# A change to a kernel

A Trainium2 kernel in raw Bass. Each change is traced through the code before it is run; then its result is given, and at the end why.

## The inputs

From the reference program:

~~~python
D_MODEL = 2048
BATCH = 1
SEQ = 256
DEPTH = 1
DN_HEADS = 8
DN_DK = 128
DN_DV = 128
CONV_W = 4
RET_HEADS = 8
RET_DK = 64
RET_DV = 128
CHUNK = 64
ROPE_BASE = 10000.0
N_KEYS = 128
N_EXPERTS = N_KEYS * N_KEYS
PK_HEADS = 8
PK_DQ = 256
PK_TOPK = 16
TOK_BLOCK = 128
PLE_DIM = 256
EPS = 1e-6
DN_QK = DN_HEADS * DN_DK
DN_V = DN_HEADS * DN_DV
CONV_CH = 2 * DN_QK + DN_V
RET_QK = RET_HEADS * RET_DK
RET_V = RET_HEADS * RET_DV
D_MIX = DN_V + RET_V
SPLIT_SIZES = (CONV_CH, DN_V, DN_HEADS, DN_HEADS, RET_QK, RET_QK, RET_V, RET_V)
IN_COLS = CONV_CH + DN_V + 2 * DN_HEADS + 2 * RET_QK + 2 * RET_V
kernel_name = "hybrid_deltanet_retention_peer_block"
_drawn_inputs = setup_inputs
def setup_inputs(seed: int = 0) -> dict:
    key = jax.random.key(seed)
    ks = jax.random.split(key, 24)
    f32 = jnp.float32
    def nrm(k, shape, scale):
        return jax.random.normal(k, shape, f32) * scale
    def gain(k, shape):
        return 1.0 + 0.02 * jax.random.normal(k, shape, f32)
    L = DEPTH
    x = nrm(ks[0], (BATCH, SEQ, D_MODEL), 1.0)
    p = nrm(ks[1], (L, BATCH, SEQ, PLE_DIM), 1.0)
    positions = (jax.random.randint(ks[2], (BATCH, 1), 0, 1024, dtype=jnp.int32)
                 + jnp.arange(SEQ, dtype=jnp.int32)[None, :])
    norm_mix = gain(ks[3], (L, D_MODEL))
    w_in = nrm(ks[4], (L, D_MODEL, IN_COLS), D_MODEL ** -0.5)
    conv_w = nrm(ks[5], (L, CONV_CH, CONV_W), CONV_W ** -0.5)
    a_log = jnp.log(jax.random.uniform(ks[6], (L, DN_HEADS), f32, 1.0, 16.0))
    dt = jnp.exp(jax.random.uniform(ks[7], (L, DN_HEADS), f32, math.log(1e-3), math.log(1e-1)))
    dt_bias = dt + jnp.log(-jnp.expm1(-dt))
    dn_norm = gain(ks[8], (L, DN_DV))
    ret_gn_w = gain(ks[9], (L, RET_V))
    ret_gn_b = nrm(ks[10], (L, RET_V), 0.02)
    w_out = nrm(ks[11], (L, D_MIX, D_MODEL), D_MIX ** -0.5)
    norm_ffn = gain(ks[12], (L, D_MODEL))
    w_pq = nrm(ks[13], (L, D_MODEL, PK_HEADS * PK_DQ), D_MODEL ** -0.5)
    sub_keys = nrm(ks[14], (L, PK_HEADS, 2, N_KEYS, PK_DQ // 2), (PK_DQ // 2) ** -0.5)
    expert_u = nrm(ks[15], (L, N_EXPERTS, D_MODEL), D_MODEL ** -0.5)
    expert_v = nrm(ks[16], (L, N_EXPERTS, D_MODEL), PK_HEADS ** -0.5)
    norm_ple = gain(ks[17], (L, D_MODEL))
    w_ple_gate = nrm(ks[18], (L, D_MODEL, D_MODEL), D_MODEL ** -0.5)
    w_ple_proj = nrm(ks[19], (L, PLE_DIM, D_MODEL), PLE_DIM ** -0.5)
    norm_final = gain(ks[20], (D_MODEL,))
    return {"x": x, "p": p, "positions": positions, "norm_mix": norm_mix, "w_in": w_in,
            "conv_w": conv_w, "a_log": a_log, "dt_bias": dt_bias, "dn_norm": dn_norm,
            "ret_gn_w": ret_gn_w, "ret_gn_b": ret_gn_b, "w_out": w_out, "norm_ffn": norm_ffn,
            "w_pq": w_pq, "sub_keys": sub_keys, "expert_u": expert_u, "expert_v": expert_v,
            "norm_ple": norm_ple, "w_ple_gate": w_ple_gate, "w_ple_proj": w_ple_proj,
            "norm_final": norm_final}
def setup_inputs(seed=0):
    import zlib
    import numpy as np
    out = dict(_drawn_inputs(seed))
    spreads = {}
    factors = {'dn_norm': 11.183,
     'ret_gn_w': 11.174,
     'ret_gn_b': 11.436,
     'norm_ffn': 7.489,
     'norm_ple': 64.0,
     'norm_final': 8.27}
    for name, (base, spread) in spreads.items():
        noise = np.random.default_rng([zlib.crc32(name.encode()), seed]).standard_normal(out[name].shape)
        drawn = base * np.exp(spread * noise) if base else spread * noise
        out[name] = __import__('jax').numpy.asarray(drawn.astype(out[name].dtype))
    for name, factor in factors.items():
        out[name] = (out[name] * factor).astype(out[name].dtype)
    return out
~~~

## The kernel

This version passes the check below. Parts that the changes do not touch are left out, as marked.

~~~python
from contextlib import ExitStack
import numpy as np
import concourse.bass as bass
from concourse import mybir
F32 = mybir.dt.float32
F32R = mybir.dt.float32r
BF16 = mybir.dt.bfloat16
I32 = mybir.dt.int32
U32 = mybir.dt.uint32
ALU = mybir.AluOpType
ACT = mybir.ActivationFunctionType
AX_X = mybir.AxisListType.X
ds = bass.ds
P = 128
SEQ = 256
# ... lines 16 to 21 left out
CONV_CH = 3 * DN_HEADS * DK
CONV_W = 4
N_KEYS = 128
PK_HEADS = 8
TOPK = 16
# ... lines 27 to 29 left out
MASKED = -1e30
LOWEST = -3.0e38
UNIT_TILES = 12
WEIGH_UNITS = 2
WEIGHINGS = TB * PK_HEADS // WEIGH_UNITS
GATE_TILES = 4
WEIGH_TILES = WEIGH_UNITS * UNIT_TILES + GATE_TILES
WEIGH_ROUNDS = WEIGH_TILES // 4
LAST_WEIGH = WEIGH_TILES * (WEIGHINGS - 1) + GATE_TILES
SPREAD = 512
G_CHUNKS = 4
G_BLOCKS = N_KEYS // G_CHUNKS
TWO_PI = 6.283185307179586
TWO_PI_PARTS = (6.28125, 0.001934051513671875, 1.2556659146142806e-06)
PI_BELOW = 3.1415925
ROUNDER = 12582912.0
LEVELS = 7
SECOND_ORDER = ((0, 4, 4), (4, 8, -4), (8, G_BLOCKS, 0))
SQUARE_LEVELS = 4
U_BANK = 6
TILE = 1024
RAW = 4
SPLIT = 2
CONV_CHUNKS = CONV_CH // P
RQK_CHUNKS = 2 * RET_HEADS * RET_DK // P
IN_CHUNKS = CONV_CHUNKS + RQK_CHUNKS
ROW_GROUPS = 6
T_ROW = 2 * IN_CHUNKS
FEW = 32
MANY = SEQ - FEW
FEW_GROUPS = P // FEW
FEW_STEPS = PK_HEADS * TOPK // FEW_GROUPS
# ... lines 62 to 67 stand in the diff
PQ_CHUNKS = PK_HEADS * 2
T_U = T_PQ + 2 * PQ_CHUNKS
CHUNKS = N_KEYS
T_V = T_U + 2 * CHUNKS
T_PLE = T_V + 2 * CHUNKS
T_GATE = T_PLE + 4
T_END = T_GATE + 8 * D // 512
TAKEN_OUT = IN_CHUNKS + ROW_GROUPS + D // 512
TAKEN_H0 = TAKEN_OUT + PQ_CHUNKS + TB
TAKEN_H = TAKEN_H0 + TB
TAKEN_PLE = TAKEN_H + 4
C_IDENT, C_IOTA, C_INVF = 0, 128, 256
C_TOKEN = 257
C_KEEP = 259
C_LEVEL = 0
C_NEGA = C_LEVEL + LEVELS * P
C_NEGD = C_NEGA + P
C_RETD = C_NEGD + P
C_MIX = C_RETD + RET_HEADS * 3 * P
def shape_consts():
    i = np.arange(P)
    keep = np.zeros((P, C_KEEP), np.float32)
    keep[:, C_IDENT:C_IDENT + P] = np.eye(P)
    keep[:, C_IOTA:C_IOTA + P] = i[None, :]
    half = np.arange(HALF, dtype=np.float32)
    inv_freq = np.float32(10000.0) ** (-half / np.float32(HALF))
    keep[:, C_INVF] = inv_freq[i % HALF]
    keep[:, C_TOKEN:C_TOKEN + TB] = i[:, None] + P * np.arange(TB)[None, :]
    mix = np.zeros((P, C_MIX), np.float32)
    for level in range(LEVELS):
        a, b = i[:, None] >> level, i[None, :] >> level
        mix[:, C_LEVEL + level * P:C_LEVEL + (level + 1) * P] = (a == b + 1) & (b % 2 == 0)
# ... lines 100 to 109 left out
def build(nc, x, w_in_cols, w_in_rows, w_ab, w_out, w_pq, expert_u, u_table, v_table, w_gate, w_ple, p_t,
          positions, norm_ffn, keep_c, mix_c, norm_cols, conv_cols, sub_keys_t, ab_cols, dn_norm, ret_gn_w,
          ret_gn_b, norm_final, out, h_spill, gate_map, few_ids, few_gates, few_scales):
    with ExitStack() as ctx:
# ... lines 114 to 117 left out
        arena = sb("arena", [P, CHUNKS * SEQ])
# ... lines 119 to 123 left out
        pre = sb("pre", [P, 2, MANY])
        stage = sb("stage", [P, 2, 2 * SEQ], F32R)
        few_index = sb("few_index", [P, 2, FEW_STEPS], U32)
        few_gate = sb("few_gate", [P, FEW_STEPS])
        few_act = sb("few_act", [P, FEW_STEPS])
        keep = sb("keep", [P, C_KEEP])
        ncol = sb("ncol", [P, 3, DC])
        gate_in_sb = sb("gate_in_sb", [P, 2, G_CHUNKS * SEQ])
# ... lines 132 to 139 left out
        small = gate_in_sb[:].rearrange("p a b -> p (a b)")
# ... lines 141 to 143 left out
        place = small[:, 1280:1536].bitcast(U32).rearrange("p (u r) -> p u r", u=16)
        gates_out = small[:, 1536:1792].rearrange("p (u r) -> p u r", u=16)
        zeros = stage[:, 1, :].bitcast(F32)
        ids = small[:, 0:2 * P].bitcast(U32).rearrange("p (q u r) -> p q u r", q=2, u=PK_HEADS)
        stages = [stage[:, 0, 0:2 * MANY], stage[:, 1, 0:2 * MANY], act_pair[:, 0, 0:2 * MANY], act_pair[:, 1, 0:2 * MANY]]
        def region(start, *shape):
            n = int(np.prod(shape))
            v = arena[:, start:start + n]
            if len(shape) == 1:
                return v
            names = "abcd"[:len(shape)]
            return v.rearrange("p (" + " ".join(names) + ") -> p " + " ".join(names),
                               **dict(zip(names[1:], shape[1:])))
        xh = region(0, TB, D)
        xn = region(4096, TB, D)
        qkv = region(8192, 24, SEQ)
        rqk = region(14336, 8, SEQ)
        rows = region(16384, ROW_GROUPS, TB, 512)
        conv_in = region(0, 2, SEQ)
        conv_y = region(22528, 2, SEQ)
        squares = region(22528, 512)
        roots = region(23552, 512)
        ab_w = region(23040, DC, 64)
        conv_w = region(24064, CONV_CHUNKS * CONV_W)
        pos_i = region(24160, SEQ).bitcast(I32)
        mixc = region(24448, C_MIX)
        mixed = region(28672, TB, D)
        weights_landed = [sem(f"weights_landed{i}") for i in range(RAW)]
        hi_ready, lo_ready = sem("hi_ready"), sem("lo_ready")
        hi_used, lo_used = sem("hi_used"), sem("lo_used")
        held = {e: sem(f"held_{e}") for e in ("act", "dve", "pool")}
        x_landed, keep_landed, conv_landed, consts_landed = ([sem(f"x_landed{b}") for b in range(TB)], sem("keep_landed"),
# ... lines 176 to 185 stand in the diff
        def load_tile(sp, n, slot, src, first=False):
            if not first:
                sp.wait_ge(lo_ready, n - RAW + 1)
            sp.dma_start(raw[:, slot, :], src).then_inc(weights_landed[slot], 16)
        def round_tile(act, n, slot, use, turn, first=False):
            act.wait_ge(weights_landed[slot], 16 * turn + 16)
            if not first:
                act.wait_ge(hi_used, n - SPLIT + 1)
                act.wait_ge(lo_ready, n - SPLIT + 1)
            act.activation(hi[:, use, :], raw[:, slot, :], ACT.Copy).then_inc(hi_ready, 1)
        def rest_tile(dve, n, slot, use, first=False):
            dve.wait_ge(hi_ready, n + 1)
            if not first:
                dve.wait_ge(lo_used, n - SPLIT + 1)
            dve.tensor_tensor(lo[:, use, :], raw[:, slot, :], hi[:, use, :].bitcast(F32),
                              ALU.subtract).then_inc(lo_ready, 1)
        def tile_at(base, i, per, k):
            assert base % RAW == 0 and per % RAW == 0
            return (base + k + per * i, (base + k) % RAW, (base + k) % SPLIT,
                    (base + k) // RAW + (per // RAW) * i)
        def pair_tile(pe, n, use, k, out_ap, turn=None, tokens=SEQ):
            def first_tokens(x):
                return x if tokens == SEQ else x.rearrange("p (h t) -> p h t", h=2)[:, :, 0:tokens]
            pe.wait_ge(hi_ready, n + 1)
            for d8 in range(8):
                d = 8 * k + d8
                if turn is not None:
                    wait_turned(pe, turn, d, 1)
                mm = pe.matmul(first_tokens(out_ap), hi[:, use, d8 * P:(d8 + 1) * P], first_tokens(act_pair[:, d, :]),
                               start=(d == 0), stop=False)
            mm.then_inc(hi_used, 1)
            pe.wait_ge(lo_ready, n + 1)
# ... lines 218 to 296 left out
        def act_turn(act, turn, w, half=None):
# ... lines 298 to 302 left out
        def dve_turn(dve, turn, w, half=None):
# ... lines 304 to 382 left out
        experts = region(0, CHUNKS, MANY)
        few_part = keep[:, C_IOTA:C_IOTA + 2 * FEW_STEPS]
        x_few, few_rows = region(CHUNKS * MANY, D), region(CHUNKS * SEQ - D, D)
        few_sum = x_few
        few_slots = [few_rows[:, 0:TILE], few_rows[:, TILE:D], region(4608, TILE), region(4608 + TILE, TILE)]
        v_cols = [small[:, 0:8 * MANY].rearrange("p (b t) -> p b t", b=8), region(CHUNKS * MANY - 2048, 8, MANY)]
# ... lines 389 to 399 left out
        map_landed, gated = [sem(f"map_landed{b}") for b in range(2)], sem("gated")
# ... lines 401 to 409 left out
        few_rows_in, x_few_ready, few_landed = sem("few_rows_in"), sem("x_few_ready"), [sem(f"few_landed{b}") for b in range(FEW_SLOTS)]
        few_done, few_pre, few_gelu = sem("few_done"), sem("few_pre"), sem("few_gelu")
# ... lines 412 to 435 left out
        def rotate(eng, at, x):
            x1, x2 = rqk[:, 2 * at:2 * at + 2], rqk[:, 2 * at + 2:2 * at + 4]
            sin_b, cos_b = (t.unsqueeze(1).broadcast_to([P, 2, SEQ]) for t in (sin_t, cos_t))
            t1, t2 = rot_tmp[:, at], rot_tmp[:, at + 1]
# ... lines 440 to 443 left out
            return eng.tensor_tensor(rot[:, at + x], t1, t2, ALU.add if x else ALU.subtract)
# ... lines 445 to 456 left out
        def _(sp):
# ... lines 458 to 464 left out
            def stream(base, source, start, stop):
                with sp.Fori(start, stop) as i:
                    for k in range(RAW):
                        n, slot, _, _ = tile_at(base, i, RAW, k)
                        load_tile(sp, n, slot, source[ds(i * RAW + k, 1)].rearrange("a p f -> (a p) f"))
# ... lines 470 to 472 left out
            sp.dma_start(gate_map.rearrange("(p a f) o -> p a (f o)", p=P, f=SPREAD),
                         zeros.unsqueeze(1).broadcast_to([P, CHUNKS * MANY // SPREAD, SPREAD])).then_inc(map_cleared, 16)
            stream(T_OUT, w_out, 0, (T_PQ - T_OUT) // RAW)
            stream(T_PQ, w_pq, 0, (T_U - T_PQ) // RAW)
            stream(T_U, expert_u, 0, (T_V - T_U) // RAW)
            map_blocks = gate_map.rearrange("(p j f) o -> j p (f o)", p=P, f=G_CHUNKS * MANY)
            def load_map(j, buf):
                sp.dma_start(gate_in_sb[:, buf, 0:G_CHUNKS * MANY], map_blocks[ds(j, 1)].rearrange("a p f -> (a p) f")
                             ).then_inc(map_landed[buf], 16)
            v_tiles = v_table.rearrange("(p c) (h f) -> h c p f", c=CHUNKS, h=2)
            def value_block(j, half=0, moved=0):
                for k in range(RAW):
                    n, slot, _, _ = tile_at(T_V + CHUNKS * half, j, RAW, k)
                    load_tile(sp, n, slot, v_tiles[half][ds((j + moved) * RAW + k, 1)].rearrange("a p f -> (a p) f"))
# ... lines 487 to 491 left out
            with sp.Fori(0, G_BLOCKS // 2 - 1) as m:
                for buf in range(2):
                    value_block(2 * m + buf)
                    sp.wait_ge(gated, 2 * m + buf + 1)
# ... lines 496 to 498 left out
            for start, stop, moved in SECOND_ORDER:
                with sp.Fori(start, stop) as m:
# ... lines 501 to 508 left out
        def _(act):
# ... lines 510 to 519 left out
            def silu_chunk(c, parity):
                hold(act, "act", convolved, c + 1)
                act.activation(qkv[:, ds(c, 1), :], conv_y[:, parity:parity + 1, :], ACT.Silu).then_inc(silu_done, 1)
# ... lines 523 to 532 left out
            with act.Fori(1, CONV_CHUNKS // 4) as i:
# ... lines 534 to 541 left out
            with act.Fori(CONV_CHUNKS // 4, CONV_CHUNKS // 2) as i:
# ... lines 543 to 546 left out
            with act.Fori(CONV_CHUNKS // 2 + 1, AB_ROUND + 1) as i:
# ... lines 548 to 550 left out
            with act.Fori(AB_ROUND + 1, IN_CHUNKS // 2) as i:
# ... lines 552 to 569 left out
            with act.Fori(0, 8) as p:
                for k in range(4):
                    round_tile(act, *tile_at(T_ROW + 16, p, 4, k))
                    if k == 0:
                        act.activation(squares, qkv2[:, ds(p, 1), :].rearrange("p a n -> p (a n)"),
# ... lines 575 to 612 left out
            with act.Fori(2, LEVELS) as level:
# ... lines 614 to 666 left out
            for i in range(1, PQ_CHUNKS // 2):
                for k in range(4):
                    round_tile(act, *tile_at(T_PQ, i, 4, k))
                    if k == 1 and i >= 3 and i % 2 == 1:
                        copy_scores(i // 2 - 1)
            act.wait_ge(h_spilled, 16)
            act.sem_inc(expert_bank, 2)
            def gelu_chunk(c, parity):
                hold(act, "act", pre_ready, c + 1)
                act.activation(experts[:, ds(c, 1), :], pre[:, parity:parity + 1, :], ACT.Gelu).then_inc(expert_bank, 1)
            def expert_round(i, first=False):
                for c in range(2):
                    for k in range(2):
                        round_tile(act, *tile_at(T_U, i, 4, 2 * c + k))
                    if not first:
                        gelu_chunk(2 * i + c - 2, c)
                    elif c == 0:
                        copy_scores(3)
            expert_round(0, first=True)
            for w in range(WEIGHINGS):
                units = slice(WEIGH_UNITS * w, WEIGH_UNITS * (w + 1))
                act.wait_ge(gates_in, w + 1)
                act.activation(gates3[:, units], gates3[:, units], ACT.Exp).then_inc(gates_exp, 1)
                if w > 0:
                    expert_round(WEIGH_ROUNDS * w)
                if w < WEIGHINGS - 1:
                    with act.Fori(WEIGH_ROUNDS * w + 1, WEIGH_ROUNDS * (w + 1)) as i:
                        expert_round(i)
            FEW_ROUND = LAST_WEIGH // 4 + 2
            with act.Fori(LAST_WEIGH // 4, FEW_ROUND) as i:
                expert_round(i)
            act.wait_ge(ids_ready, 1)
# ... lines 699 to 705 stand in the diff
                return x.rearrange("(g s) n -> g s n", g=FEW_GROUPS)
            for g in range(FEW_GROUPS):
                at = slice(g * FEW, (g + 1) * FEW)
                picks = slice(g * FEW_STEPS, (g + 1) * FEW_STEPS)
                act.dma_start(few_index[at], few_ids.rearrange("s q h r -> s q (h r)")[:, :, picks]).then_inc(few_read, 16)
                act.dma_start(few_gate[at], few_gates.rearrange("s h r -> s (h r)")[:, picks]).then_inc(few_read, 16)
# ... lines 712 to 718 stand in the diff
                    hold(act, "act", lo_used, T_V + v - 3)
                act.activation(stages[c][:, 0:MANY].unsqueeze(1), experts[:, ds(4 * r + c, 1), :],
                               ACT.Copy).then_inc(stage_hi_ready, 1)
            def value_round(half, i, here, following, first=False):
                for c in range(4):
                    v = CHUNKS * half + 4 * i + c
                    round_tile(act, T_V + v, c % RAW, c % SPLIT, T_V // RAW + CHUNKS // RAW * half + i)
                    if first and c < 2:
                        gelu_chunk(CHUNKS - 2 + c, c)
                    if c < 4 - AHEAD:
                        stage_chunk(v + AHEAD, here, c + AHEAD)
                    elif following is not None:
                        if half == 0 and c == 4 - AHEAD and i is not G_BLOCKS - 1:
                            hold(act, "act", gated, i + 2)
                        stage_chunk(v + AHEAD, following, c + AHEAD - 4)
            act.wait_ge(gated, 1)
            for c in range(AHEAD):
                stage_chunk(c, 0, c, first=True)
            value_round(0, 0, 0, 1, first=True)
# ... lines 738 to 748 stand in the diff
            with act.Fori(8, CHUNKS // 8) as i:
                value_round(1, i, i, i + 1)
            act.wait_ge(stage_lo_ready, CHUNKS + CHUNKS // 2)
            act.dma_start(xh, h_spill.rearrange("(b p) d -> p b d", p=P)).then_inc(h_back, 16)
            act.dma_start(p_rows, p_t).then_inc(p_landed, 16)
            with act.Fori(CHUNKS // 8, G_BLOCKS - 1) as i:
                value_round(1, i, i, i + 1)
            act.wait_ge(p_landed, 16)
            act.activation(act_hi[:, 8:10, :], p_rows, ACT.Copy).then_inc(p_hi_ready, 1)
            value_round(1, G_BLOCKS - 1, G_BLOCKS - 1, None)
            warm_root(act)
            act.wait_ge(stage_lo_ready, 2 * CHUNKS)
            act.dma_start(final_w, norm_final.partition_broadcast(P)).then_inc(final_landed, 16)
            for k in range(2):
                round_tile(act, *tile_at(T_PLE, 0, 4, k))
            for tb in range(TB):
                act.wait_ge(taken, TAKEN_H0 - TB + tb + 1)
                square(act, xh, tb, 0, 2)
            round_tile(act, *tile_at(T_PLE, 0, 4, 2))
            for tb in range(TB):
                act.wait_ge(taken, TAKEN_H - TB + tb + 1)
                square(act, xh, tb, 1, 2)
            act_turn(act, 3, 2, half=0)
            round_tile(act, *tile_at(T_PLE, 0, 4, 3))
            act_root(act, 2)
            round_tile(act, *tile_at(T_GATE, 0, 4, 0))
            act_turn(act, 3, 2, half=1)
            round_tile(act, *tile_at(T_GATE, 0, 4, 1))
            act.wait_ge(gate_scale_ready, 1)
            def sigmoid_group(g, parity):
                act.wait_ge(lo_used, T_GATE + 8 * g + 8)
# ... lines 780 to 793 left out
        def _(dve):
# ... lines 795 to 799 left out
            for k in range(2):
                rest_tile(dve, *tile_at(0, 0, 4, k)[:3], first=True)
            dve_turn(dve, 0, 0)
            dve.wait_ge(conv_landed, 16)
            def convolve(c, parity):
# ... lines 805 to 810 left out
                dve.tensor_scalar(y, src, conv_w[:, ds(4 * c + 3, 1)], None, ALU.mult)
                for s in range(1, CONV_W):
                    dve.drain()
                    e = dve.scalar_tensor_tensor(y[:, s:], src[:, 0:SEQ - s], conv_w[:, ds(4 * c + 3 - s, 1)],
                                                 y[:, s:], ALU.mult, ALU.add)
                e.then_inc(convolved, 1)
            def take_rqk(c, parity):
                dve.wait_ge(lo_used, 2 * c + 2)
                dve.tensor_reduce(rqk[:, ds(c - CONV_CHUNKS, 1), :], both_halves(parity).unsqueeze(1), AX_X,
                                  ALU.add).then_inc(taken, 1)
            def chunk_round(base, i, after, skip=0):
                for c in range(2):
                    for k in range(2)[skip * (1 - c):]:
                        rest_tile(dve, *tile_at(base, i, 4, 2 * c + k)[:3], first=start_of_stream(base, i, c))
# ... lines 825 to 827 left out
            with dve.Fori(2, CONV_CHUNKS // 2) as i:
# ... lines 829 to 835 left out
            with dve.Fori(CONV_CHUNKS // 2 + 1, AB_ROUND + 1) as i:
                chunk_round(0, i, lambda i, c: take_rqk(2 * i + c - 1, 1 - c))
            ab_rest(1)
            with dve.Fori(AB_ROUND + 1, IN_CHUNKS // 2) as i:
                chunk_round(0, i, lambda i, c: take_rqk(2 * i + c - 1, 1 - c))
            def take_rows(g, parity):
                dve.wait_ge(lo_used, T_ROW + 8 * g + 8)
                dve.tensor_scalar(rows[:, ds(g, 1)].rearrange("p a b c -> p (a b) c"),
                                  ps[:, 2 - 2 * parity:4 - 2 * parity, :], 1.0, None, ALU.mult).then_inc(taken, 1)
            def group_round(base, i, take, first=False, skip=0, between={}):
                for g in range(2):
                    for k in range(8):
                        if 8 * g + k >= skip:
                            rest_tile(dve, *tile_at(base, i, 16, 8 * g + k)[:3])
# ... lines 850 to 946 left out
            def mask_blocks(level, g):
                mask = level_mask[:, level:level + 1] if isinstance(level, int) else level_mask[:, ds(level, 1)]
# ... lines 949 to 969 left out
            def ret_finish(tb, step):
# ... lines 971 to 977 left out
                elif step == 1:
                    dve.tensor_tensor(r, r, mixed[:, 0, 0:1024], ALU.mult)
                elif step == 2:
# ... lines 981 to 1060 left out
            for k in range(2):
                rest_tile(dve, *tile_at(T_OUT, 0, 4, k)[:3])
            dve_turn(dve, 1, None)
            def take_out(g, parity):
                dve.wait_ge(lo_used, T_OUT + 8 * g + 8)
                dve.tensor_tensor(xh[:, :, ds(512 * g, 512)], ps[:, 2 - 2 * parity:4 - 2 * parity, :],
                                  xn[:, :, ds(512 * g, 512)], ALU.add).then_inc(taken, 1)
            dve.wait_ge(x_again, 16)
            group_round(T_OUT, 0, take_out, first=True, skip=2)
            with dve.Fori(1, 2) as i:
# ... lines 1071 to 1073 left out
            rest_tile(dve, *tile_at(T_PQ, 0, 4, 0)[:3])
            dve_norm(dve, 1, 4, TB + 8)
            dve.sem_inc(few_scaled, 1)
            rest_tile(dve, *tile_at(T_PQ, 0, 4, 1)[:3])
            dve_turn(dve, 2, 1)
            def take_query(c, parity):
                dve.wait_ge(lo_used, T_PQ + 2 * c + 2)
                dve.tensor_reduce(query_t[:, ds(c, 1), :], both_halves(parity).unsqueeze(1), AX_X, ALU.add).then_inc(taken, 1)
            chunk_round(T_PQ, 0, lambda i, c: c and take_query(0, 0), skip=2)
            with dve.Fori(1, PQ_CHUNKS // 4) as i:
                chunk_round(T_PQ, i, lambda i, c: take_query(2 * i + c - 1, 1 - c))
            def take_pre(c, parity):
                dve.wait_ge(lo_used, T_U + 2 * c + 2)
                dve.wait_ge(expert_bank, c + 1)
                dve.tensor_reduce(pre[:, parity, :], both_halves(U_BANK + parity)[:, 0:MANY, :], AX_X,
                                  ALU.add).then_inc(pre_ready, 1)
            def expert_tile(w, u, k):
                before = LAST_WEIGH - WEIGH_TILES * (WEIGHINGS - w)
                rest_tile(dve, *tile_at(T_U + before, u, UNIT_TILES, k)[:3])
                if k % 2 == 1:
                    take_pre(before // 2 + UNIT_TILES // 2 * u + (k - 3) // 2, (k - 3) // 2 % 2)
            def choose(unit, tile):
# ... lines 1096 to 1112 left out
                    dve.tensor_copy(key_in, scores[:, ds(unit, 1)].rearrange("p a k n -> p (a k) n"))
# ... lines 1114 to 1127 left out
                    dve.tensor_copy(best_all[:, ds(unit, 1), :], best.unsqueeze(1))
# ... lines 1129 to 1146 left out
                    for k in range(2):
                        dve.tensor_reduce(picks_all[:, k, ds(unit, 1), :], picked[:, k], AX_X, ALU.add)
                    dve.drain()
                    tile(11)
            def plain(start, stop):
                with dve.Fori(start // 2, stop // 2) as i:
                    for k in range(4):
                        rest_tile(dve, *tile_at(T_U, i, 4, k)[:3])
                        if k % 2 == 1:
                            take_pre(2 * i + (k - 3) // 2, (k - 3) // 2 % 2)
            def weigh(w):
# ... lines 1158 to 1161 left out
                for tb in range(TB):
                    dve.tensor_scalar(place_f[:, tb::TB], picks_all[:, 1, units][:, tb::TB], float(MANY),
                                      keep[:, C_TOKEN + tb:C_TOKEN + tb + 1], ALU.mult, ALU.add)
                dve.drain()
                dve.scalar_tensor_tensor(place_f, picks_all[:, 0, units], float(N_KEYS * MANY), place_f, ALU.mult, ALU.add)
                dve.drain()
                dve.tensor_copy(place[:, units], place_f)
                if w == 0:
                    for k in range(1, 4):
                        rest_tile(dve, *tile_at(T_U, 0, 4, k)[:3])
                    take_pre(0, 0)
                else:
                    plain(first, first + GATE_TILES // 2)
                dve.wait_ge(gates_exp, w + 1)
                dve.tensor_reduce(gate_sum[:, 0:WEIGH_UNITS], gates3[:, units], AX_X, ALU.add)
                dve.drain()
                dve.reciprocal(gate_sum[:, 0:WEIGH_UNITS], gate_sum[:, 0:WEIGH_UNITS])
                dve.drain()
                dve.tensor_tensor(gates_out[:, units], gates3[:, units],
                                  gate_sum[:, 0:WEIGH_UNITS].unsqueeze(2).broadcast_to([P, WEIGH_UNITS, TOPK]), ALU.mult)
                dve.drain().then_inc(gates_ready, 1)
            def query_tile(u, k):
                n = PQ_CHUNKS + UNIT_TILES * 2 // 3 * u + 2 * (k // 3) + k % 3
                if k % 3 < 2:
                    rest_tile(dve, *tile_at(T_PQ, 0, 4, n)[:3])
                    if n % 2 == 1:
                        take_query(n // 2 - 1, (n // 2 - 1) % 2)
            dve.wait_ge(scores_ready, TB)
            for u in range(WEIGH_UNITS):
                choose(u, lambda k: query_tile(u, k))
            rest_tile(dve, *tile_at(T_U, 0, 4, 0)[:3])
            take_query(PQ_CHUNKS - 1, 1)
            weigh(0)
            dve.wait_ge(scores_ready, 8)
            for w in range(1, WEIGHINGS):
                with dve.Fori(0, WEIGH_UNITS) as u:
                    choose(WEIGH_UNITS * w + u, lambda k: expert_tile(w, u, k))
                weigh(w)
            few_picks = picks_all.rearrange("p k (h b) r -> p k h b r", b=TB)[:, :, :, TB - 1, :]
            dve.scalar_tensor_tensor(ids_f[:, 0], few_picks[:, 0], float(N_KEYS), few_picks[:, 1], ALU.mult, ALU.add)
            dve.drain()
            for q in range(2):
# ... lines 1204 to 1210 stand in the diff
            for q in range(2):
                c = slice(TILE * q, TILE * (q + 1))
# ... lines 1213 to 1224 stand in the diff
                rows_in = few_slots[slot]
                dve.wait_ge(few_landed[slot], 16 * landed)
                if n < FEW_STEPS:
                    e = dve.tensor_tensor_reduce(rows_in, rows_in, x_few[:, c], 1.0, 0.0, ALU.mult, ALU.add,
                                                 few_part[:, 2 * r + q:2 * r + q + 1])
                elif r == 0:
                    e = dve.tensor_scalar(few_sum[:, c], rows_in, few_act[:, 0:1], None, ALU.mult)
                else:
                    e = dve.scalar_tensor_tensor(few_sum[:, c], rows_in, few_act[:, r:r + 1], few_sum[:, c],
                                                 ALU.mult, ALU.add)
                e.then_inc(few_done, 1)
            def few_sums():
                dve.drain()
                dve.tensor_reduce(few_act[:], few_part.rearrange("p (r q) -> p r q", q=2), AX_X,
                                  ALU.add).then_inc(few_pre, 1)
            def few_weigh():
                dve.wait_ge(few_gelu, 1)
                dve.tensor_tensor(few_act[:], few_act[:], few_gate[:], ALU.mult)
# ... lines 1243 to 1260 stand in the diff
                dve.wait_ge(stage_hi_ready, v + 1)
                dve.tensor_tensor(stages[c][:, MANY:2 * MANY].unsqueeze(1), experts[:, ds(4 * r + c, 1), :],
                                  stages[c][:, 0:MANY].unsqueeze(1).bitcast(F32), ALU.subtract).then_inc(stage_lo_ready, 1)
            def value_tile(half, i, c):
                v = CHUNKS * half + 4 * i + c
                rest_tile(dve, T_V + v, c % RAW, c % SPLIT)
                if v + AHEAD < 2 * CHUNKS:
                    stage_rest(v + AHEAD)
            def take_half(half):
                dve.wait_ge(lo_used, T_V + CHUNKS * (half + 1))
                for b in range(8):
                    dve.tensor_reduce(v_cols[half][:, b], ps[:, b, 0:2 * MANY].rearrange("p (h t) -> p t h", h=2), AX_X,
                                      ALU.add).then_inc(v_taken, 1)
            apply_gates(0)
            for v in range(AHEAD):
                stage_rest(v)
            for j in range(G_BLOCKS):
                for c in range(4):
                    if c == 1 and j + 1 < G_BLOCKS:
                        if j == G_BLOCKS - 2:
                            dve.wait_ge(expert_bank, CHUNKS + 2)
                        apply_gates(j + 1)
# ... lines 1283 to 1295 stand in the diff
                    dst = xh[:, tb, half * 1024:(half + 1) * 1024].rearrange("p (b n) -> p b n", b=2)
                    dve.tensor_tensor(dst, ps[:, 4 * half + 2 * tb:4 * half + 2 * tb + 2, :], dst,
                                      ALU.add).then_inc(taken, 1)
            dve.memset(selector_few[:, 0:FEW_FROM], 0.0)
            dve.tensor_reduce(selector_few[:, FEW_FROM:P], ident.rearrange("p (g s) -> p s g", g=FEW_GROUPS), AX_X,
                              ALU.add).then_inc(selector_few_ready, 1)
            dve.wait_ge(p_hi_ready, 1)
            dve.tensor_tensor(act_lo[:, 8:10, :], p_rows, act_hi[:, 8:10, :].bitcast(F32),
                              ALU.subtract).then_inc(p_lo_ready, 1)
            rest_tile(dve, *tile_at(T_PLE, 0, 4, 0)[:3])
            take_half(1)
            dve.wait_ge(h_back, 16)
            add_experts(0)
            rest_tile(dve, *tile_at(T_PLE, 0, 4, 1)[:3])
            add_experts(1)
            rest_tile(dve, *tile_at(T_PLE, 0, 4, 2)[:3])
            take_ple(dve, 0)
            dve_turn(dve, 3, 2, half=0)
            rest_tile(dve, *tile_at(T_PLE, 0, 4, 3)[:3])
            take_ple(dve, 1)
            dve_scale(dve, 2, 2, TB + 8 + 4)
            dve.sem_inc(gate_scale_ready, 1)
            take_ple(dve, 2)
            rest_tile(dve, *tile_at(T_GATE, 0, 4, 0)[:3])
            take_ple(dve, 3)
            dve_turn(dve, 3, 2, half=1)
            rest_tile(dve, *tile_at(T_GATE, 0, 4, 1)[:3])
            def gate_ple(g):
                dve.wait_ge(sigmoid_ready, g + 1)
                s = gate_sig[:, g % 2]
                dve.tensor_tensor(s, s, ple[:, :, 512 * g:512 * (g + 1)], ALU.mult)
            def add_ple(g):
# ... lines 1328 to 1346 left out
        def _(pool):
# ... lines 1348 to 1366 left out
                    pool.tensor_tensor(out_ap, src, trig_p, ALU.subtract)
                    pool.drain()
                    src = out_ap
                pool.tensor_scalar(out_ap, out_ap, quarter * TWO_PI, 0.0, ALU.add, ALU.add)
                pool.drain()
                pool.tensor_scalar(out_ap, out_ap, PI_BELOW, -PI_BELOW, ALU.min, ALU.max).then_inc(angles_ready, 1)
                pool.drain()
            pool.wait_ge(ab_used, 2)
            pool.memset(zeros, 0.0).then_inc(zeros_ready, 1)
            pool.wait_ge(taken, IN_CHUNKS)
            pool.wait_ge(trig_ready, 2)
            for x in range(2):
                rotate(pool, 2, x).then_inc(k_rotated, 1)
            pool.wait_ge(rows_silu, 2)
            z = rows[:, 0:2].rearrange("p g b c -> p (g b c)").rearrange("p (n d) -> p n d", d=P)
            pool.tensor_tensor(z, z, dn_w.unsqueeze(1).broadcast_to([P, 16, P]), ALU.mult).then_inc(z_weighted, 1)
            meet(pool)
            pool.wait_ge(map_cleared, 16)
            for w in range(WEIGHINGS):
                pool.wait_ge(gates_ready, w + 1)
                for unit in range(WEIGH_UNITS * w, WEIGH_UNITS * (w + 1)):
                    if unit >= TB:
                        pool.wait_ge(gates_placed[unit % TB], 16 * TOPK * (unit // TB))
                    for r in range(TOPK):
                        n = P if unit % TB == 0 else FEW_FROM
                        pool.indirect_dma_start(
                            gate_map, bass.IndirectOffsetOnAxis(ap=place[0:n, unit, r:r + 1], axis=0),
                            gates_out[0:n, unit, r:r + 1], None, compute_op=ALU.add).then_inc(gates_placed[unit % TB], 16)
            pool.wait_ge(few_read, 16 * 3 * FEW_GROUPS)
            pool.wait_ge(x_few_ready, 2)
            for n in range(2 * FEW_STEPS):
                r, table = n % FEW_STEPS, u_table if n < FEW_STEPS else v_table
# ... lines 1399 to 1407 stand in the diff
                    pool.indirect_dma_start(few_slots[slot], None, table.rearrange("e (h f) -> (e h) f", h=2),
                                            bass.IndirectOffsetOnAxis(ap=few_index[:, q, r:r + 1], axis=0)
                                            ).then_inc(few_landed[slot], 16)
            pool.wait_ge(final_landed, 16)
            for g in range(3):
                pool.wait_ge(taken, TAKEN_PLE + g + 1)
                c = slice(512 * g, 512 * (g + 1))
                pool.tensor_tensor(final[:, :, c], xh[:, :, c], final_w[:, c].unsqueeze(1).broadcast_to([P, TB, 512]),
                                   ALU.mult).then_inc(weighted, 1)
        @block.tensor
        def _(pe):
            pe.wait_ge(x_landed[0], 16)
            pe.wait_ge(x_landed[1], 16)
            pe.wait_ge(diag_ready, 1)
            pe_turn(pe, xh)
            def pair_chunk(base, i, c, turn=None, bank=0, between=None, tokens=SEQ):
                for k in range(2):
                    n, _, use, _ = tile_at(base, i, 4, 2 * c + k)
                    pair_tile(pe, n, use, k, ps[:, bank + c, :], turn=turn, tokens=tokens)
                    if between and k == 0:
                        between()
            pair_chunk(0, 0, 0, turn=0)
            pair_chunk(0, 0, 1)
            def ab_products(half):
                pe.wait_ge(ab_hi_ready, half + 1)
                pe.wait_ge(ab_lo_ready, half + 1)
                for d8 in range(8):
                    d, o = 8 * half + d8, ps[0:64, 4, 0:SEQ]
                    pe.matmul(o, ab_part(0)[:, d8], act_hi[:, d, :], start=(d == 0), stop=False)
                    pe.matmul(o, ab_part(0)[:, d8], act_lo[:, d, :], start=False, stop=False)
                    mm = pe.matmul(o, ab_part(1)[:, d8], act_hi[:, d, :], start=False, stop=(d == DC - 1))
                mm.then_inc(ab_used, 1)
            for start, stop in ((1, AB_ROUND), (AB_ROUND, IN_CHUNKS // 2)):
                with pe.Fori(start, stop) as i:
# ... lines 1442 to 1447 left out
            def row_groups(base, count, taken_before, turn=None, between=None, bank=0):
# ... lines 1449 to 1458 left out
                with pe.Fori(1, count // 2) as i:
# ... lines 1460 to 1480 left out
            for h in range(RET_HEADS):
# ... lines 1482 to 1486 left out
                for m, (c0, c1), at in ((0, (0, SEQ), 0), (1, (P, SEQ), SEQ)):
                    for x12 in range(2):
                        mm = pe.matmul(ps[:, h, at:at + c1 - c0], rot[rowsl, 2 + x12, g, m * P:(m + 1) * P],
# ... lines 1490 to 1607 left out
            def expert_round(i):
                for c in range(2):
                    if not (isinstance(i, int) and i == 0):
                        pe.wait_ge(pre_ready, 2 * i + c - 1)
                    pair_chunk(T_U, i, c, bank=U_BANK, tokens=MANY,
                               between=(lambda: score_keys(3)) if isinstance(i, int) and c == 0 else None)
            expert_round(0)
            with pe.Fori(1, CHUNKS // 2) as i:
                expert_round(i)
            def value_round(half, i, first=False):
                for c in range(4):
                    v, use = CHUNKS * half + 4 * i + c, c % SPLIT
                    pe.wait_ge(hi_ready, T_V + v + 1)
                    pe.wait_ge(stage_lo_ready, v + 1)
                    for b in range(8):
                        if first and c == 0 and half == 1:
                            pe.wait_ge(v_taken, b + 1)
                        if first and c == 0 and half == 0 and b >= U_BANK:
                            pe.wait_ge(pre_ready, CHUNKS - 1 + b - U_BANK)
                        mm = pe.matmul(ps[:, b, 0:2 * MANY], hi[:, use, b * P:(b + 1) * P], stages[c],
# ... lines 1628 to 1630 left out
                    for b in range(8):
                        mm = pe.matmul(ps[:, b, 0:MANY], lo[:, use, b * P:(b + 1) * P], stages[c][:, 0:MANY],
                                       start=False, stop=False, skip_group_check=True)
                    mm.then_inc(lo_used, 1)
            def expert_rows(half):
                pe.wait_ge(v_taken, 8 + (4 if half == 0 else 8))
                for tb in range(TB):
                    if tb == 1:
                        pe.wait_ge(selector_few_ready, 1)
                        pe.wait_ge(few_done, 4 * FEW_STEPS)
# ... lines 1641 to 1654 left out
            for half in range(2):
                value_round(half, 0, first=True)
                with pe.Fori(1, CHUNKS // 4) as i:
# ... lines 1658 to 1671 left out
def kernel(**inputs):
# ... lines 1673 to 1686 left out
    at = _np.cumsum([0, CONV_CH, 1024, 8, 8, 512, 512, 1024, 1024])
    conv, z, ga, gb, rq, rk, rv, rg = (w_in[:, at[i]:at[i + 1]] for i in range(8))
# ... lines 1689 to 1694 left out
    arrays = {
# ... lines 1696 to 1701 left out
        "expert_u": u.transpose(1, 2, 4, 3, 0).reshape(2 * CHUNKS, P, TILE),
# ... lines 1703 to 1726 left out
    args.append(nc.dram_tensor("gate_map", (P * CHUNKS * MANY, 1), F32, kind="Internal").ap())
# ... lines 1728 to 1733 left out
~~~

## The check

Each version is built for the chip and then run in the instruction-level simulator with its race detector on. The run must end, and the outputs must be finite and agree with the reference within bounds. A version can fail by a data race, a semaphore race, a deadlock, NaN or inf, wrong values, a read of memory that it has not written, or a refusal by the build. The simulator fills memory that was never written with NaN and refuses most reads of bytes that still belong to an earlier tile.

## Change 1, to the kernel above

~~~diff
--- before.py
+++ after.py
@@ -62,6 +62,7 @@
 FEW_FROM = P - FEW
 AHEAD = 2
 FEW_SLOTS = 4
+FEW_PAIRS = 8
 AB_ROUND = IN_CHUNKS // 2 - 2
 T_OUT = T_ROW + 8 * ROW_GROUPS
 T_PQ = T_OUT + 8 * D // 512
@@ -176,10 +177,11 @@
                                                              sem("conv_landed"), sem("consts_landed"))
         ones_ready = sem("ones_ready")
         def few_slot(n, q):
-            if n < FEW_STEPS:
+            m = 2 * (n - FEW_STEPS) + q
+            if m < FEW_PAIRS:
                 return q, n + 1
-            m = 2 * (n - FEW_STEPS) + q
-            return m % FEW_SLOTS, m // FEW_SLOTS + 1 + (FEW_STEPS if m % FEW_SLOTS < 2 else 0)
+            m -= FEW_PAIRS
+            return m % FEW_SLOTS, m // FEW_SLOTS + 1 + (FEW_STEPS + FEW_PAIRS // 2 if m % FEW_SLOTS < 2 else 0)
         def hold(eng, name, s, value):
             eng.wait_ge(s, value)
             eng.sem_inc(held[name], 1)
@@ -699,7 +701,7 @@
             act.dma_start(few_ids, ids[FEW_FROM:P]).then_inc(few_written, 16)
             act.dma_start(few_gates, gates_out.rearrange("p (h b) r -> p h b r", b=TB)[FEW_FROM:P, :, TB - 1, :]
                           ).then_inc(few_written, 16)
-            with act.Fori(FEW_ROUND, FEW_ROUND + 6) as i:
+            with act.Fori(FEW_ROUND, FEW_ROUND + 2) as i:
                 expert_round(i)
             act.wait_ge(few_written, 16 * 3)
             def by_group(x):
@@ -712,7 +714,7 @@
                 act.dma_start(few_stat[at], few_scales).then_inc(few_read, 16)
                 act.dma_start(x_few[at], h_spill[MANY:SEQ, :]).then_inc(few_rows_in, 16)
             act.dma_start(few_rows, norm_ffn.partition_broadcast(P)).then_inc(few_rows_in, 16)
-            with act.Fori(FEW_ROUND + 6, CHUNKS // 2) as i:
+            with act.Fori(FEW_ROUND + 2, CHUNKS // 2) as i:
                 expert_round(i)
             def stage_chunk(v, r, c, first=False):
                 if not first:
@@ -738,11 +740,11 @@
             with act.Fori(1, G_BLOCKS - 1) as i:
                 value_round(0, i, i, i + 1)
             value_round(0, G_BLOCKS - 1, G_BLOCKS - 1, SECOND_ORDER[0][2])
+            act.wait_ge(few_pre, 1)
+            act.activation(few_act[:], few_act[:], ACT.Gelu).then_inc(few_gelu, 1)
             with act.Fori(0, 3) as i:
                 value_round(1, i, i + 4, i + 5)
             value_round(1, 3, 7, 0)
-            act.wait_ge(few_pre, 1)
-            act.activation(few_act[:], few_act[:], ACT.Gelu).then_inc(few_gelu, 1)
             with act.Fori(4, 7) as i:
                 value_round(1, i, i - 4, i - 3)
             value_round(1, 7, 3, 8)
@@ -1204,7 +1206,7 @@
                 dve.tensor_scalar(ids_f[:, 1 - q], ids_f[:, 0], 2.0, 1.0 - q, ALU.mult, ALU.add)
                 dve.drain()
             dve.tensor_copy(ids, ids_f).then_inc(ids_ready, 1)
-            FEW_CHUNK = CHUNKS - 8
+            FEW_CHUNK = CHUNKS - 16
             plain(LAST_WEIGH // 2, FEW_CHUNK)
             dve.wait_ge(few_rows_in, 16 * (FEW_GROUPS + 1))
             dve.wait_ge(few_read, 16 * 3 * FEW_GROUPS)
@@ -1213,12 +1215,6 @@
                 dve.scalar_tensor_tensor(x_few[:, c], x_few[:, c], few_stat[:], few_rows[:, c], ALU.mult,
                                          ALU.mult).then_inc(x_few_ready, 1)
                 plain(FEW_CHUNK + 2 * q, FEW_CHUNK + 2 * q + 2)
-            plain(FEW_CHUNK + 4, CHUNKS)
-            def apply_gates(j):
-                dve.wait_ge(map_landed[j % 2], 16 * (j // 2) + 16)
-                a = experts[:, ds(G_CHUNKS * j, G_CHUNKS), :]
-                dve.tensor_tensor(a, a, gate_in_sb[:, j % 2, 0:G_CHUNKS * MANY].rearrange("p (c t) -> p c t", c=G_CHUNKS),
-                                  ALU.mult).then_inc(gated, 1)
             def few_half(n, q):
                 r, c = n % FEW_STEPS, slice(TILE * q, TILE * (q + 1))
                 slot, landed = few_slot(n, q)
@@ -1243,18 +1239,28 @@
                 dve.drain()
             halves_u = [(n, q) for n in range(FEW_STEPS) for q in range(2)]
             halves_v = [(n, q) for n in range(FEW_STEPS, 2 * FEW_STEPS) for q in range(2)]
-            def few_work(half, i, c):
-                at = 16 * half * 8 + 4 * i + c
+            def few_work(at):
                 if at in FEW_AT:
                     FEW_AT[at]()
             FEW_AT = {}
-            FEW_U_FROM, FEW_U_TO, FEW_V_FROM, FEW_V_TO = 2, 140, 147, 253
+            FEW_U_FROM, FEW_U_TO, FEW_V_FROM, FEW_V_TO = -22, 118, 132, 252
             for k, (n, q) in enumerate(halves_u):
                 FEW_AT[FEW_U_FROM + k * (FEW_U_TO - FEW_U_FROM) // len(halves_u)] = lambda n=n, q=q: few_half(n, q)
             FEW_AT[FEW_U_TO] = few_sums
             FEW_AT[FEW_V_FROM - 1] = few_weigh
             for k, (n, q) in enumerate(halves_v):
                 FEW_AT[FEW_V_FROM + k * (FEW_V_TO - FEW_V_FROM) // len(halves_v)] = lambda n=n, q=q: few_half(n, q)
+            for i in range(FEW_CHUNK // 2 + 2, CHUNKS // 2):
+                for k in range(4):
+                    rest_tile(dve, *tile_at(T_U, i, 4, k)[:3])
+                    if k % 2 == 1:
+                        take_pre(2 * i + (k - 3) // 2, (k - 3) // 2 % 2)
+                    few_work(4 * i + k - 2 * CHUNKS)
+            def apply_gates(j):
+                dve.wait_ge(map_landed[j % 2], 16 * (j // 2) + 16)
+                a = experts[:, ds(G_CHUNKS * j, G_CHUNKS), :]
+                dve.tensor_tensor(a, a, gate_in_sb[:, j % 2, 0:G_CHUNKS * MANY].rearrange("p (c t) -> p c t", c=G_CHUNKS),
+                                  ALU.mult).then_inc(gated, 1)
             def stage_rest(v):
                 p, c = v % CHUNKS // 4, v % 4
                 r = p if v < CHUNKS else p + next(moved for start, stop, moved in SECOND_ORDER if start <= p < stop)
@@ -1283,13 +1289,13 @@
                     value_tile(0, j, c)
                     if j == 0 and c == 0:
                         take_pre(CHUNKS - 1, 1)
-                    few_work(0, j, c)
+                    few_work(4 * j + c)
             for i in range(CHUNKS // 4):
                 for c in range(4):
                     value_tile(1, i, c)
                     if i == 0 and c == 0:
                         take_half(0)
-                    few_work(1, i, c)
+                    few_work(CHUNKS + 4 * i + c)
             def add_experts(half):
                 for tb in range(TB):
                     dve.wait_ge(rows_done, TB * half + tb + 1)
@@ -1399,9 +1405,9 @@
                 for q in range(2):
                     slot, _ = few_slot(n, q)
                     m = 2 * (n - FEW_STEPS) + q
-                    if m >= FEW_SLOTS:
+                    if m >= FEW_PAIRS + FEW_SLOTS:
                         pool.wait_ge(few_done, 2 * n + q - FEW_SLOTS + 1)
-                    elif m >= 2:
+                    elif m >= FEW_PAIRS + 2:
                         pool.wait_ge(stage_lo_ready, CHUNKS + 14)
                     elif n >= 1:
                         pool.wait_ge(few_done, 2 * n + q - 1)
~~~

### Trace

1. Hunks in order.
 - `FEW_PAIRS = 8`: a new constant.
 - `few_slot`: the first 8 V halves (m = 0..7) now stay in slots 0 and 1; later ones use m-8 over four slots, with count offset FEW_STEPS+4 for slots 0 and 1.
 - ACT: the group reads (`few_index`, `few_gate`, `few_stat`, `x_few`, `few_rows`) move from after round FEW_ROUND+5 to after FEW_ROUND+1.
 - ACT: the `few_act` Gelu moves from after `value_round(1, 3, ...)` to after half 0.
 - DVE: `FEW_CHUNK` goes from 120 to 112; the trailing `plain` is replaced; `apply_gates` is defined later.
 - DVE: `few_work(at)` gets new keys, and rounds from `FEW_CHUNK // 2 + 2` are unrolled with few work inside.
 - DVE: the value-loop calls are re-indexed.
 - Pool: the thresholds are shifted by FEW_PAIRS.

2. Numbers. FEW_STEPS = 8·16/4 = 32, MANY = 224, WEIGHINGS = 8, WEIGH_TILES = 28, LAST_WEIGH = 28·7+4 = 200, FEW_ROUND = 52. ACT rounds are now 50..51, 52..53, 54..63, so all 64 rounds remain. DVE: `plain(100, 112)` is rounds 50..55, `plain(112, 114)` is 56, `plain(114, 116)` is 57, and the new loop is `range(58, 64)`. No round is missed or repeated.

3. Does the unrolled loop keep the `take_pre` sequence? Round 57 ends with chunk 114. Round 58 at k=1 takes 2·58-1 = 115 with parity (-1)%2 = 1, and at k=3 takes 116 with parity 0. Round 63 takes 125 and 126, and chunk 127 is taken by the retained `take_pre(CHUNKS - 1, 1)`. Each call keeps its `lo_used` wait: chunk 115 needs T_U+232, whose tiles (up to n = T_U+231) were rested in round 57. Closed.

4. Can the earlier ACT reads deadlock with DVE? ACT first needs `ids_ready`, signalled before `plain(100, ...)`. Its rounds 52 and 53 run Gelu on chunks 102..105, which need `pre_ready` up to 106. DVE supplies chunks up to 110 before it stops at `few_rows_in`. Rounds 54 and 55, which DVE needs for its tiles, follow only the `few_written` wait and DMA issues. That wait depends on DMAs whose issue does not need DVE's later progress. Counts: `few_rows_in` is 4 group loads plus norm_ffn = 5·16, matching `16 * (FEW_GROUPS + 1)`; `few_read` is 3·4·16. Closed.

5. Do the earlier loads overwrite live bytes? `x_few` is words 28672..30719 and `few_rows` is 30720..32767. `experts` ends at 128·224 = 28672, so Gelu outputs stay below. `mixed` shares the range but belongs to the output-projection stage. Some aliases stand in omitted lines; the loads are still behind `ids_ready`, which follows every `choose` and `weigh` on DVE. No printed reader remains between old and new places.

6. `few_part` is `keep` columns 128..191, the iota. It is now first written at key -22. The last `choose` is before `plain(100, ...)` on the same engine. The later printed use of `keep` in this area is `ident`, columns 0..127. The token columns at 257 are not touched. Closed.

7. Keys. U: -22 + k·140//64, so k=0 gives -22, k=1 gives -20, k=32 gives 48, k=63 gives -22+137 = 115. The unrolled loop calls with 4·58-256 = -24 through -1, then the value loops give 0..127 and 128..255. Sums are at 118, weigh at 131. V: 132 + k·120//64: 132, 133, 135, ..., k=63 gives 250. Steps are at least 1 in V and 2 in U, so no key is overwritten. All 128 halves run, matching PE's `few_done` wait of `4 * FEW_STEPS`.

8. First half at -22: `few_half(0, 0)` waits `few_landed[0]` at 16. Pool issues that gather after `few_read` and `x_few_ready` 2. Both increments occur before round 57 on DVE, ahead of key -22. Pool's preceding gate scatters wait `gates_ready` up to 8, given before `plain(100, ...)`. No cycle.
 The Trainium skill's VectorE page says that issue order does not make a same-engine read-after-write safe. Is `x_few` read too soon? Its write increments `x_few_ready`, Pool waits for 2, and the gather's landing gates the DVE read. That chain orders it. It also keeps slots 0/1 from replacing norm_ffn while the scale still reads `few_rows`.

9. Slots and counts. U uses slot q, count n+1, reaching 32. V m=0..7 is n=32..35, counts 33..36 on slots 0/1. m=8 gives slot 0, count 0+1+36 = 37; m=9 gives slot 1, count 37; m=10 gives slot 2, count 1; m=12 gives slot 0, count 38. m=63 gives m-8=55, slot 3, count 14. Each count is the exact number of gathers on that slot.

10. Pool reuse waits, with t = 2n+q. For m<10, the slot's last user is t-2, and `few_done` ≥ t-1 covers it. At m=0, t=64 waits 63; at m=8, t=72 waits 71, correct because m=6 held slot 0. At m=12, t=76 waits 73, covering t=72; at m=14, t=78 waits 75, covering m=10. No two gathers share an incomplete `few_landed` semaphore: each earlier one was consumed after its full count. The semaphore-sharing suspicion closes here.

11. Slots 2/3 are words 4608..6655, expert chunks 20..29. Half 1 starts with moved blocks 4..7, chunks 16..31. `stage_lo_ready` ≥ 142 means staging v=141, chunk 29, has completed, and each DVE stage waits for `stage_hi_ready`, so ACT's reads are past too. m=10 and 11 are the first users and take that wait. Could it block DVE? `stage_rest(141)` runs at index 139, while m=10 is consumed at 132+18 = 150. The seven waits before need only earlier `few_done` values. Closed.

12. Moved Gelu. ACT waits `few_pre` after issuing tiles up to 127 and staging up to 129. DVE signals it at index 118, needing no half-1 ACT tile. ACT's last staging needs `lo_used` T_V+126, which DVE and PE reach without `few_gelu`. DVE waits for `few_gelu` at 131, and ACT has issued it before half-1 rounds, so DVE tiles 128..131 follow it. After few_weigh's multiply, the retained `dve.drain()` precedes V at 132. `few_sum` aliases `x_few`, whose last U read is at index 115.

13. Tail: the last slot use is index 250; `final_w` waits `stage_lo_ready` 256, reached at index 253. `xh` reload covers words 0..4095, below slots 2/3. `p_rows` placement is left out; its DMA trigger is unchanged. The operands of few work are unchanged in shape and engine.

14. Forecast: no fault found. The riskiest new access is the gather of V half m=8..11 across the two-slot to four-slot switch. `elif m >= FEW_PAIRS + 2` with `stage_lo_ready`, and the `few_done` ≥ t-1 branch for m=8 and 9, close it. The residual risk is an alias in omitted lines. The version is expected to pass.

Verdict before the run: it passes the check (chance of passing: 88 in 100).

### Result

The version passed the check. It also gave the right result on a Trainium2 chip.

## Why change 1 passed

A near version deadlocked:

~~~text
DeadlockException: Deadlock detected!
simulate(): machine quiescent with 23 timeline(s) still parked — deadlock:
  core 0 I-12695: parked on SemWait { wait: SyncWait { sync_type: semaphore, id: 105, ant_name: Some("lo_ready"), wait_mode: sem_ge_reg, wait_value: None, wait_reg: Some("PE_tmp_12680") }, receive_overhead_ns: 29 }
  core 0 I-13440: parked on SemWait { wait: SyncWait { sync_type: semaphore, id: 105, ant_name: Some("lo_ready"), wait_mode: sem_ge_reg, wait_value: None, wait_reg: Some("SP_tmp_431") }, receive_overhead_ns: 0 }
[cut]
~~~

From that version to this one:

~~~diff
--- before.py
+++ after.py
@@ -63,4 +63,5 @@
 AHEAD = 2
 FEW_SLOTS = 4
+FEW_PAIRS = 8
 AB_ROUND = IN_CHUNKS // 2 - 2
 T_OUT = T_ROW + 8 * ROW_GROUPS
@@ -177,8 +178,9 @@
         ones_ready = sem("ones_ready")
         def few_slot(n, q):
-            if n < FEW_STEPS:
+            m = 2 * (n - FEW_STEPS) + q
+            if m < FEW_PAIRS:
                 return q, n + 1
-            m = 2 * (n - FEW_STEPS) + q
-            return m % FEW_SLOTS, m // FEW_SLOTS + 1 + (FEW_STEPS if m % FEW_SLOTS < 2 else 0)
+            m -= FEW_PAIRS
+            return m % FEW_SLOTS, m // FEW_SLOTS + 1 + (FEW_STEPS + FEW_PAIRS // 2 if m % FEW_SLOTS < 2 else 0)
         def hold(eng, name, s, value):
             eng.wait_ge(s, value)
@@ -1404,7 +1406,7 @@
                     slot, _ = few_slot(n, q)
                     m = 2 * (n - FEW_STEPS) + q
-                    if m >= FEW_SLOTS:
+                    if m >= FEW_PAIRS + FEW_SLOTS:
                         pool.wait_ge(few_done, 2 * n + q - FEW_SLOTS + 1)
-                    elif m >= 2:
+                    elif m >= FEW_PAIRS + 2:
                         pool.wait_ge(stage_lo_ready, CHUNKS + 14)
                     elif n >= 1:
~~~

The tightest place is the first gather into slots 2 and 3. `few_slots` puts them at arena words 4608 to 6655, which hold expert chunks 20 to 29. Pool therefore waits `pool.wait_ge(stage_lo_ready, CHUNKS + 14)`, that is 142. The rule comes from the code: DVE must reach that count before its own program waits for the gathered half. `stage_rest(141)` runs at index 139 of the value tiles.

In this version V halves m = 0 to 7 stay in slots 0 and 1, and 8 and 9 also land there. Slot 2 is first used at m = 10, consumed at 132 + 1200//64 = 150, eleven indices after 139.

The near version sent m = 2 to slot 2 under `elif m >= 2`. DVE consumes m = 2 at 132 + 240//64 = 135, where `stage_lo_ready` stands at only 138. Pool waits for 142, DVE waits for `few_landed[2]`, and DVE alone could supply the missing increments. DVE then issues no further `rest_tile`, which fits the printed timelines parked on `lo_ready`, one on a PE register and one on an SP register. The DVE and Pool waits are likely among the cut lines. The kernel before the change was protected by `FEW_V_FROM` = 147, which put m = 2 at 150. This version passed in the simulator and gave the right result on the chip.

The trace in hindsight. The forecast was right. Step 11 decided it: `stage_rest(141)` at index 139 against m = 10 at 150, with the question whether the wait could block DVE. Steps 9 and 10 recount correctly for slots, landed counts and reuse waits.

Step 11 is false in "The seven waits before": the halves before m = 10 are m = 0 to 9, ten of them. Their Pool waits do rest only on `few_done`, so the conclusion stands.

Step 5 rested partly on left-out lines for aliases of the `x_few` and `few_rows` range, and step 13 on the unseen placement of `p_rows`. The passing run settles these doubts for the run made.

To carry over. When consumption of prefetched data is moved earlier in an engine's program, find the first item whose prefetch waits on a counter that this same engine increments, and check that the required increment comes before the consuming wait.
